# A change to a kernel

A Trainium2 kernel in Tile for eight cores. Each change is traced through the code before it is run; then its result is given, and at the end why.

## The inputs

From the reference program:

~~~python
D_MODEL = 1024
BATCH = 1
SEQ = 1024
DEPTH = 1
MEM_LEN = 256
SB_HEADS = 8
SB_HEAD_DIM = D_MODEL // 16
SB_WIDTH = SB_HEADS * SB_HEAD_DIM
SB_BLOCK = 128
RET_HEADS = 4
RET_QK_DIM = D_MODEL // 8
RET_V_DIM = 2 * RET_QK_DIM
RET_QK_WIDTH = RET_HEADS * RET_QK_DIM
RET_V_WIDTH = RET_HEADS * RET_V_DIM
RET_CHUNK = 128
ROPE_BASE = 10000.0
N_BRANCHES = 2
OFF_SB_Q = 0
OFF_SB_K = OFF_SB_Q + SB_WIDTH
OFF_SB_V = OFF_SB_K + SB_WIDTH
OFF_RET_Q = OFF_SB_V + SB_WIDTH
OFF_RET_K = OFF_RET_Q + RET_QK_WIDTH
OFF_RET_V = OFF_RET_K + RET_QK_WIDTH
OFF_RET_G = OFF_RET_V + RET_V_WIDTH
OFF_GATE = OFF_RET_G + RET_V_WIDTH
IN_WIDTH = OFF_GATE + N_BRANCHES * D_MODEL
MEM_HEADS = 4
MEM_HEAD_DIM = D_MODEL // MEM_HEADS
FFN_HIDDEN = -(-8 * D_MODEL // (3 * 256)) * 256
DN_ALPHA = (2.0 * DEPTH) ** 0.25
DN_BETA = (8.0 * DEPTH) ** -0.25
LN_EPS = 1e-5
kernel_name = "hybrid_stickbreak_retention_deepnorm"
_drawn_inputs = setup_float32
def setup_float32(seed: int = 0) -> dict:
    key = jax.random.key(0)
    ks = jax.random.split(key, 24)
    nrm = lambda k, shape: jax.random.normal(k, shape, jnp.float32)
    def dense(k, fan_in, fan_out, scale=1.0):
        return nrm(k, (DEPTH, fan_in, fan_out)) * (fan_in ** -0.5) * scale
    gain = lambda k: 1.0 + 0.02 * nrm(k, (DEPTH, D_MODEL))
    bias = lambda k, n: 0.02 * nrm(k, (DEPTH, n))
    col_scale = jnp.concatenate([
        jnp.ones((OFF_SB_V,), jnp.float32),
        jnp.full((SB_WIDTH,), DN_BETA, jnp.float32),
        jnp.ones((2 * RET_QK_WIDTH,), jnp.float32),
        jnp.full((RET_V_WIDTH,), DN_BETA, jnp.float32),
        jnp.ones((RET_V_WIDTH + N_BRANCHES * D_MODEL,), jnp.float32)])
    mem_kv_scale = jnp.concatenate([jnp.ones((D_MODEL,), jnp.float32),
                                    jnp.full((D_MODEL,), DN_BETA, jnp.float32)])
    return {
        "x": nrm(ks[0], (BATCH, SEQ, D_MODEL)),
        "mem": nrm(ks[1], (BATCH, MEM_LEN, D_MODEL)),
        "w_in": dense(ks[2], D_MODEL, IN_WIDTH) * col_scale,
        "b_gate": bias(ks[3], N_BRANCHES * D_MODEL),
        "w_sb_o": dense(ks[4], SB_WIDTH, D_MODEL),
        "w_ret_o": dense(ks[5], RET_V_WIDTH, D_MODEL),
        "w_mix_o": dense(ks[6], D_MODEL, D_MODEL, DN_BETA),
        "ln1_g": gain(ks[7]),
        "ln1_b": bias(ks[8], D_MODEL),
        "w_mem_q": dense(ks[9], D_MODEL, D_MODEL),
        "w_mem_kv": dense(ks[10], D_MODEL, 2 * D_MODEL) * mem_kv_scale,
        "w_mem_o": dense(ks[11], D_MODEL, D_MODEL, DN_BETA),
        "ln2_g": gain(ks[12]),
        "ln2_b": bias(ks[13], D_MODEL),
        "w_ffn_in": dense(ks[14], D_MODEL, 2 * FFN_HIDDEN, DN_BETA),
        "w_ffn_out": dense(ks[15], FFN_HIDDEN, D_MODEL, DN_BETA),
        "ln3_g": gain(ks[16]),
        "ln3_b": bias(ks[17], D_MODEL),
    }
def setup_float32(seed=0):
    import zlib
    import numpy as np
    out = dict(_drawn_inputs(seed))
    spreads = {}
    factors = {'b_gate': 38.346,
     'ln1_g': 7.769,
     'ln1_b': 8.092,
     'ln2_g': 7.929,
     'ln2_b': 7.542,
     'ln3_g': 8.162,
     'ln3_b': 8.212}
    for name, (base, spread) in spreads.items():
        noise = np.random.default_rng([zlib.crc32(name.encode()), seed]).standard_normal(out[name].shape)
        drawn = base * np.exp(spread * noise) if base else spread * noise
        out[name] = __import__('jax').numpy.asarray(drawn.astype(out[name].dtype))
    for name, factor in factors.items():
        out[name] = (out[name] * factor).astype(out[name].dtype)
    return out
def setup_inputs():
    return {k: jnp.asarray(v).astype(jnp.bfloat16) for k, v in setup_float32(0).items()}
~~~

## The kernel

This version passes the check below.

~~~python
import math
import ml_dtypes
import numpy as np
import concourse.bass as bass
from concourse import mybir
from concourse.libnrt import PhysicalAddress, get_dma_mask_from_physical, logical_to_physical_core_id
BF = mybir.dt.bfloat16
F32 = mybir.dt.float32
ACT = mybir.ActivationFunctionType
ALU = mybir.AluOpType
AX = mybir.AxisListType
ALPHA = 2.0 ** 0.25
EPS = 1e-5
GROUPS = [list(range(8))]
def input_shard_spec():
    return {}
def _chip(arm):
    base = arm.logical - arm.logical % 8
    return arm.logical % 8, [logical_to_physical_core_id(base + r, arm.node_id_4, trn_type="TRN2") for r in range(8)]
def _engines(src, dsts, per):
    free, got = 0xFFFF, {}
    for d in sorted(dsts, key=lambda d: bin(get_dma_mask_from_physical(src, d)).count("1")):
        ok = [e for e in range(16) if (free & get_dma_mask_from_physical(src, d)) >> e & 1][:per]
        assert len(ok) == per
        got[d] = sum(1 << e for e in ok)
        free &= ~got[d]
    return got
def _send_all(tc, cc, sem, pieces_of):
    for arm in tc.SwitchCoreId([mybir.EngineType.Pool]):
        rank, phys = _chip(arm)
        masks = _engines(phys[rank], phys, 2)
        transfers = []
        for r in range(8):
            pa = PhysicalAddress.from_phys(phys[r])
            transfers.append(bass.RemoteDMATransfer(
                dma_engine_mask=masks[phys[r]],
                pieces=[([a], [bass.Dst(b, rid=pa.rid, pnc=pa.pnc, write_sem=sem.sem)]) for a, b in pieces_of(rank, r)],
            ))
        cc.remote_dma_fused(transfers)
def _send_qk(tc, cc, sem, src, dst):
    for arm in tc.SwitchCoreId([mybir.EngineType.Pool]):
        rank, phys = _chip(arm)
        to = [phys[rank], phys[rank ^ 1]]
        masks = _engines(phys[rank], to, 8)
        cc.remote_dma_fused([bass.RemoteDMATransfer(
            dma_engine_mask=masks[d],
            pieces=[([src], [bass.Dst(dst[:, rank % 2, :], rid=PhysicalAddress.from_phys(d).rid, pnc=PhysicalAddress.from_phys(d).pnc, write_sem=sem.sem)])]) for d in to])
    cc.wait_inc(sem, 16, acquire=[dst[:]])
def _send_pair(tc, cc, sem, pieces):
    for arm in tc.SwitchCoreId([mybir.EngineType.Pool]):
        rank, phys = _chip(arm)
        peer = phys[rank ^ 1]
        pa = PhysicalAddress.from_phys(peer)
        cc.remote_dma_fused([bass.RemoteDMATransfer(
            dma_engine_mask=_engines(phys[rank], [peer], 8)[peer],
            pieces=[([a], [bass.Dst(b, rid=pa.rid, pnc=pa.pnc, write_sem=sem.sem)]) for a, b in pieces])])
    cc.wait_inc(sem, 8, acquire=[b for _, b in pieces])
def _consts():
    bf = ml_dtypes.bfloat16
    i = np.arange(128)
    ident = np.eye(128, dtype=np.float32)
    maskneg = np.where(i[None, :] >= i[:, None], -1e30, 0.0)
    mask01 = (i[None, :] >= i[:, None]).astype(np.float32)
    ones = np.ones((128, 128), np.float32)
    misc = np.concatenate([ident, maskneg, ones / 1024, ones / 256, ], 1).astype(bf)
    half = 64
    inv = (1.0 / (np.float32(10000.0) ** (np.arange(half, dtype=np.float32) / np.float32(half)))).astype(np.float32)
    ang = (np.arange(1024, dtype=np.float32)[:, None] * inv[None, :]).astype(np.float32)
    cos = np.cos(ang).T
    sin = np.sin(ang).T
    rope = np.concatenate([np.concatenate([cos, cos], 0), np.concatenate([sin, -sin], 0)], 1).astype(bf)
    lg = np.log1p(-np.exp2(-5.0 - np.arange(4, dtype=np.float64)))
    pos = np.arange(1024, dtype=np.float64)
    ksc = np.exp(lg[:, None] * (512.0 - pos)[None, :]) * (128.0 ** -0.5)
    ksc = ksc.reshape(4, 8, 128).transpose(0, 2, 1).astype(np.float32)
    isc = np.exp(lg[:, None] * (pos - 512.0)[None, :]).astype(bf)
    dec = np.where(mask01 > 0, np.exp(lg[:, None, None] * (i[None, None, :] - i[None, :, None])), 0.0) * (128.0 ** -0.5)
    return misc, rope, ksc, isc, dec.astype(np.float32)
def kernel(tc, ins, outs):
    nc = tc.nc
    out = outs[0]
    misc_np, rope_np, ksc_np, isc_np, dec_np = _consts()
    misc_d = nc.inline_tensor(misc_np, name="c_misc")
    rope_d = nc.inline_tensor(rope_np, name="c_rope")
    ksc_d = nc.inline_tensor(ksc_np, name="c_ksc")
    isc_d = nc.inline_tensor(isc_np, name="c_isc")
    dec_d = nc.inline_tensor(dec_np, name="c_dec")
    PE, AC = mybir.EngineType.PE, mybir.EngineType.Activation
    x = ins["x"][0]
    mem = ins["mem"][0]
    w_in = ins["w_in"][0]
    kt = lambda w: w.rearrange("(k p) c -> p k c", p=128)
    w_in_k = kt(w_in)
    pid = nc.sync.partition_id()
    head2 = pid // 2
    half = pid % 2
    tl = tc.sbuf_pool(name="tl", bufs=1)
    ra = tc.sbuf_pool(name="ringA", bufs=10)
    pp = tc.psum_pool(name="ps", bufs=1)
    with tl as tl, ra as ringA, pp as psp, tc.manual_schedule(engines={PE, AC, mybir.EngineType.SP, mybir.EngineType.Pool}):
        def ps(shape, dt=F32, tag="g", bufs=4):
            return psp.tile(shape, dt, name="ps", tag=tag, bufs=bufs)
        def slot(ring):
            return ring.tile([128, 8, 512], BF, name="wr", tag="wr")
        def load_cols(ring, w_k, c0, n=512):
            t = slot(ring)
            nc.sync.dma_start(out=t[:, :, 0:n], in_=w_k[:, :, c0:c0 + n])
            return t
        def load_after(ins_, load):
            tc.add_manual_dep(load.ins, ins_.ins.name, mybir.DependencyInfo(mybir.DependencyClass.Sync, mybir.DependencyReason.DATA), reason="an exchange first")
        def copy(e, out, in_):
            return nc.scalar.copy(out, in_) if e == "A" else nc.vector.tensor_copy(out, in_)
        def transpose_rows(dst, src, e):
            p = ps([128, 8, 128], BF, "t", 2)
            for k in range(8):
                nc.tensor.transpose(p[:, k, :], src[:, k * 128:(k + 1) * 128], ident)
            return copy(e, dst, p[:])
        def lin1(w, src, mn=4):
            p = ps([128, 4, 128])
            for m in range(mn):
                for k in range(8):
                    nc.tensor.matmul(p[:, m, :], w[:, k, m * 128:(m + 1) * 128], src[:, k, :], start=k == 0, stop=k == 7)
            return p
        def linT(dst_fn, wch, src, kn=8):
            for hf in range(len(wch)):
                p = ps([128, 4, 128])
                for m in range(4):
                    for k in range(kn):
                        nc.tensor.matmul(p[:, m, :], wch[hf][:, k, m * 128:(m + 1) * 128], src[:, k, :], start=k == 0, stop=k == kn - 1)
                dst_fn(hf, p)
        nc.scalar.preload_act_table_set("sigmoid_and_others")
        sbT = tl.tile([128, 4, 128], BF, name="sbT")
        rtT = tl.tile([128, 8, 128], BF, name="rtT")
        kv = tl.tile([128, 8, 512], BF, name="kv")
        gate = tl.tile([128, 16, 128], BF, name="gate")
        sg = tl.tile([128, 8, 128], BF, name="sg")
        xoT = tl.tile([128, 8, 128], BF, name="xoT")
        vT = tl.tile([128, 2], F32, name="vT")
        nbg = tl.tile([128, 1], F32, name="nbg")
        epsc = tl.tile([128, 1], F32, name="epsc")
        nc.gpsimd.memset(epsc[:], EPS)
        epsa = tl.tile([128, 1], F32, name="epsa")
        nc.gpsimd.memset(epsa[:], EPS / ALPHA ** 2)
        ln3 = tl.tile([128, 2, 1024], BF, name="ln3")
        misc = tl.tile([128, 4, 128], BF, name="misc")
        ident, maskneg, mean1024, mean256 = (misc[:, i, :] for i in range(4))
        send_kv = tl.tile([128, 512], BF, name="send_kv")
        IA = 1.0 / ALPHA
        with tc.sbuf_pool(name="p1", bufs=1) as p1:
            wgc = [p1.tile([128, 8, 128], BF, name="wgc%d" % t) for t in range(3)]
            xT = p1.tile([128, 8, 1024], BF, name="xT")
            wsbqk = p1.tile([128, 8, 2, 64], BF, name="wsbqk")
            wvv = p1.tile([128, 8, 192], BF, name="wvv")
            wrqk = p1.tile([128, 8, 128], BF, name="wrqk")
            krow = p1.tile([128, 8, 128], BF, name="krow")
            idle = krow[:, 0:4, :].rearrange("p a b -> p (a b)")
            nc.vector.memset(idle, 0.0)
            pw = ps([128, 512])
            def warm0(n):
                for _ in range(n):
                    nc.tensor.matmul(pw[:], idle[:, 0:128], idle, start=True, stop=True)
            warm0(13)
            def xT_in(r, n):
                nc.sync.dma_start_transpose(out=xT[:, :, r:r + n], in_=x[r:r + n, :])
            xT_in(0, 256)
            pid_a = nc.scalar.partition_id()
            for t in range(2):
                nc.scalar.dma_start(out=wsbqk[:, :, t, :], in_=w_in_k[:, :, bass.ds(pid_a * 64 + t * 512, 64)])
            nc.scalar.dma_start(out=wvv[:, :, 0:64], in_=w_in_k[:, :, bass.ds(pid_a * 64 + 1024, 64)])
            nc.scalar.dma_start(out=wvv[:, :, 64:192], in_=w_in_k[:, :, bass.ds(pid_a * 128 + 2560, 128)])
            nc.sync.dma_start(out=misc[:], in_=misc_d[:, :].rearrange("p (a b) -> p a b", b=128))
            xT_in(256, 256)
            xT_in(512, 256)
            xT_in(768, 256)
            nc.sync.dma_start(out=wrqk[:], in_=w_in_k[:, :, bass.ds(head2 * 128 + half * 512 + 1536, 128)])
            rope = p1.tile([128, 2, 1024], BF, name="rope")
            nc.sync.dma_start(out=rope[:], in_=rope_d[:, :].rearrange("p (a b) -> p a b", a=2))
            nc.sync.dma_start_transpose(out=xoT[:], in_=x[bass.ds(pid * 128, 128), :])
            mslot = slot(ringA)
            wmkv = mslot[:, 0:4, :].rearrange("p a b -> p (a b)").rearrange("p (k t c) -> p k t c", k=8, t=2)
            memT = mslot[:, 4:8, :].rearrange("p a b -> p (a b)").rearrange("p (k c) -> p k c", k=8)
            nc.sync.dma_start_transpose(out=memT, in_=mem[:, :])
            w_mkv_k = kt(ins["w_mem_kv"][0])
            for t in range(2):
                nc.sync.dma_start(out=wmkv[:, :, t, :], in_=w_mkv_k[:, :, bass.ds(pid * 128 + t * 1024, 128)])
            isc = p1.tile([128, 1024], BF, name="isc")
            nc.sync.dma_start(out=isc[:], in_=isc_d[bass.ds(head2, 1), :].broadcast_to([128, 1024]))
            dec = p1.tile([128, 128], F32, name="dec")
            nc.sync.dma_start(out=dec[:], in_=dec_d[bass.ds(head2, 1), :, :].rearrange("o p c -> (o p) c"))
            ksc = p1.tile([128, 8], F32, name="ksc")
            nc.sync.dma_start(out=ksc[:], in_=ksc_d[bass.ds(head2, 1), :, :].rearrange("o p c -> (o p) c"))
            def load_gc(t):
                return nc.sync.dma_start(out=wgc[t][:], in_=w_in_k[:, :, bass.ds(pid * 128 + 3584 + t * 1024, 128)])
            load_gc(0)
            load_gc(1)
            vecs = tl.tile([2, 128], BF, name="vecs")
            nc.sync.dma_start(out=vecs[0:2, :], in_=ins["b_gate"][0].rearrange("(t a b) -> t a b", t=2, b=128)[:, bass.ds(pid, 1), :].rearrange("t o b -> (t o) b"))
            qT = p1.tile([128, 1024], BF, name="qT")
            kT = p1.tile([128, 1024], BF, name="kT")
            nc.gpsimd.memset(qT[64:128, :], 0.0)
            nc.gpsimd.memset(kT[64:128, :], 0.0)
            vsb = p1.tile([128, 8, 64], BF, name="vsb")
            vrt = p1.tile([128, 8, 128], BF, name="vrt")
            def QK(r, n):
                p = ps([128, 512])
                for k in range(8):
                    nc.tensor.matmul(p[:, 0:n], wsbqk[:, k, :, :], xT[:, k, r:r + n], start=k == 0, stop=k == 7)
                nc.vector.tensor_scalar(qT[0:64, r:r + n], p[0:64, 0:n], 0.125, None, ALU.mult)
                nc.scalar.copy(kT[0:64, r:r + n], p[64:128, 0:n])
            def VV(r):
                p = ps([128, 2, 256])
                for j in range(2):
                    for k in range(8):
                        nc.tensor.matmul(p[:, j, 0:192], xT[:, k, (r + j) * 128:(r + j + 1) * 128], wvv[:, k, :], start=k == 0, stop=k == 7)
                nc.vector.tensor_copy(vsb[:, r:r + 2, :], p[:, :, 0:64])
                nc.scalar.copy(vrt[:, r:r + 2, :], p[:, :, 64:192])
            send_sb = p1.tile([64, 8, 128], BF, name="send_sb")
            send_rt = p1.tile([128, 8, 128], BF, name="send_rt")
            send_g = p1.tile([128, 3, 1024], BF, name="send_g")
            send_qk = p1.tile([128, 1024], BF, name="send_qk")
            W, WT = {}, {}
            def Z(i):
                K = (i + 1) * 128
                beta = p1.tile([128, 1024], BF, name="beta", bufs=3)
                rem = p1.tile([128, 1024], F32, name="rem", bufs=3)
                for c in range(0, K, 512):
                    n = min(512, K - c)
                    last = c + n == K
                    p = ps([128, 512], F32, "z", 2)
                    nc.tensor.matmul(p[:, 0:n], qT[:, i * 128:(i + 1) * 128], kT[:, c:c + n], start=True, stop=not last)
                    if last:
                        nc.tensor.matmul(p[:, n - 128:n], ident, maskneg, start=False, stop=True)
                    nc.scalar.activation(rem[:, c:c + n], p[:, 0:n], ACT.Sigmoid, scale=-1.0)
                    nc.scalar.activation(beta[:, c:c + n], p[:, 0:n], ACT.Sigmoid)
                R = p1.tile([128, 1024], BF, name="R", bufs=3)
                nc.gpsimd.memset(R[:, K - 1:K], 1.0)
                nc.vector.tensor_tensor_scan(R[:, K - 2::-1], rem[:, K - 1:0:-1], rem[:, K - 1:0:-1], 1.0, ALU.mult, ALU.min)
                if i < 4 or i > 5:
                    nc.gpsimd.tensor_tensor(beta[:, 0:K], beta[:, 0:K], R[:, 0:K], ALU.mult)
                else:
                    nc.vector.tensor_tensor(beta[:, 0:K], beta[:, 0:K], R[:, 0:K], ALU.mult)
                W[i] = beta
            def T(i, e):
                p = ps([128, 8, 128], BF, "t", 2)
                for j in range(i + 1):
                    nc.tensor.transpose(p[:, j, :], W[i][:, j * 128:(j + 1) * 128], ident)
                wT = p1.tile([128, 8, 128], BF, name="wT", bufs=2)
                WT[i] = wT
                return copy(e, wT[:, 0:i + 1, :], p[:, 0:i + 1, :])
            def PV(i):
                po = ps([64, 128])
                for j in range(i + 1):
                    nc.tensor.matmul(po[:], vsb[:, j, :], WT[i][:, j, :], start=j == 0, stop=j == i)
                nc.vector.tensor_copy(send_sb[:, i, :], po[:])
            rqk = p1.tile([128, 2, 1024], BF, name="rqk")
            rq, rk = rqk[:, 0, :], rqk[:, 1, :]
            rqs = p1.tile([128, 1024], BF, name="rqs")
            def RP(c):
                sl = slice(c * 512, (c + 1) * 512)
                p = ps([128, 512])
                for k in range(8):
                    nc.tensor.matmul(p[:], wrqk[:, k, :], xT[:, k, sl], start=k == 0, stop=k == 7)
                raw = p1.tile([128, 512], BF, name="rraw", bufs=2)
                nc.scalar.copy(raw[:], p[:])
                ta = p1.tile([128, 512], BF, name="ra", bufs=2)
                tb = p1.tile([128, 512], BF, name="rb", bufs=2)
                nc.vector.tensor_tensor(tb[0:64, :], raw[64:128, :], rope[64:128, 1, sl], ALU.mult)
                nc.vector.tensor_tensor(tb[64:128, :], raw[0:64, :], rope[0:64, 1, sl], ALU.mult)
                nc.vector.tensor_tensor(ta[:], raw[:], rope[:, 0, sl], ALU.mult)
                return nc.vector.tensor_tensor(send_qk[:, sl], ta[:], tb[:], ALU.add)
            def RQS():
                nc.vector.tensor_tensor(rqs[:], rq, isc[:], ALU.mult)
            st = p1.tile([128, 8, 128], BF, name="st")
            state = p1.tile([128, 7, 128], BF, name="state")
            def KR():
                p = ps([128, 8, 128], BF, "t", 2)
                for j in range(7):
                    nc.tensor.transpose(p[:, j, :], rk[:, j * 128:(j + 1) * 128], ident)
                nc.vector.tensor_tensor(krow[:, 0:7, :], p[:, 0:7, :], ksc[:, 0:7].unsqueeze(2).broadcast_to([128, 7, 128]), ALU.mult)
            def SD(h):
                p = ps([128, 4, 128])
                for a in range(4):
                    n = h * 4 + a
                    nc.tensor.matmul(p[:, a, :], rk[:, n * 128:(n + 1) * 128], rq[:, n * 128:(n + 1) * 128], start=True, stop=True)
                nc.vector.tensor_tensor(st[:, h * 4:h * 4 + 4, :], p[:], dec[:].unsqueeze(1).broadcast_to([128, 4, 128]), ALU.mult)
            def SN():
                sums = p1.tile([128, 1024], F32, name="rem", bufs=3)
                sn = sums[:].rearrange("p (n c) -> p n c", c=128)
                for h in range(2):
                    ns = range(4) if h == 0 else range(4, 7)
                    p = ps([128, 4, 128])
                    for n in ns:
                        nc.tensor.matmul(p[:, n % 4, :], krow[:, n, :], vrt[:, n, :], start=True, stop=True)
                    for n in ns:
                        if n:
                            nc.vector.tensor_tensor(sn[:, n, :], p[:, n % 4, :], sn[:, n - 1, :], ALU.add)
                        else:
                            nc.vector.tensor_copy(sn[:, 0, :], p[:, 0, :])
                return sn
            def ST(sn):
                nc.scalar.copy(state[:], sn[:, 0:7, :])
            def RO(h):
                p = ps([128, 4, 128])
                for a in range(4):
                    n = h * 4 + a
                    nc.tensor.matmul(p[:, a, :], vrt[:, n, :], st[:, n, :], start=True, stop=n == 0)
                    if n:
                        nc.tensor.matmul(p[:, a, :], state[:, n - 1, :], rqs[:, n * 128:(n + 1) * 128], start=False, stop=True)
                return copy("AV"[h], send_rt[:, h * 4:h * 4 + 4, :], p[:])
            def MK():
                p = ps([128, 512])
                for k in range(8):
                    nc.tensor.matmul(p[:, 0:256], wmkv[:, k, 0, :], memT[:, k, :], start=k == 0, stop=k == 7)
                for m in range(2):
                    for k in range(8):
                        nc.tensor.matmul(p[:, 256 + m * 128:384 + m * 128], memT[:, k, m * 128:(m + 1) * 128], wmkv[:, k, 1, :], start=k == 0, stop=k == 7)
                return nc.scalar.copy(send_kv[:], p[:])
            def VECS():
                pv = ps([128, 64], BF, "t", 2)
                nc.tensor.transpose(pv[:, 0:2], vecs[:], ident[0:2, 0:2])
                nc.vector.tensor_copy(vT[:], pv[:, 0:2])
                nc.vector.tensor_scalar(nbg[:], pv[:, 1:2], -1.0, None, ALU.mult)
            def rstd_of(dst, var, eps):
                nc.scalar.activation(dst, var, ACT.Ln, bias=eps[:])
                nc.scalar.activation(dst, dst, ACT.Exp, scale=-0.5)
            def residual(src, third=None):
                p = [ps([128, 512], F32, "z", 2) for _ in range(2)]
                if third:
                    p = [(p[0], 0, 512), (p[1], 512, 256), (ps([128, 512], F32, third, {"t": 2, "g": 4}[third]), 768, 256)]
                else:
                    p = [(p[0], 0, 512), (p[1], 512, 512)]
                return p
            def residual_mm(p, src, cs):
                for b, c0, n in (p[c] for c in cs):
                    for m in range(n // 128):
                        nc.tensor.matmul(b[:, m * 128:(m + 1) * 128], src[:, c0 // 128 + m, :], ident, start=m == 0, stop=False, skip_group_check=True)
            def head_norm():
                rt2 = p1.tile([128, 8, 128], BF, name="beta", bufs=3)
                nc.vector.tensor_tensor(rt2[:], rtT[:], rtT[:], ALU.mult)
                pm = ps([128, 4, 128])
                pq = ps([128, 4, 128])
                for src, p in ((rtT, pm), (rt2, pq)):
                    for h in range(4):
                        for e in range(2):
                            nc.tensor.matmul(p[:, h, :], mean256, src[:, 2 * h + e, :], start=e == 0, stop=e == 1)
                var = p1.tile([128, 8, 128], F32, name="rem", bufs=3)
                msq = var[:, 4:8, :]
                rs = p1.tile([128, 8, 128], BF, name="R", bufs=3)
                tn = p1.tile([128, 8, 128], BF, name="R", bufs=3)
                e2 = lambda a: a.rearrange("p (h e) c -> p h e c", e=2)
                bc2 = lambda a: a.unsqueeze(2).broadcast_to([128, 2, 2, 128])
                def half_of(hf):
                    h2, h4 = slice(2 * hf, 2 * hf + 2), slice(4 * hf, 4 * hf + 4)
                    nc.scalar.activation(msq[:, h2, :], pm[:, h2, :], ACT.Square)
                    nc.vector.tensor_tensor(var[:, h2, :], pq[:, h2, :], msq[:, h2, :], ALU.subtract)
                    nc.scalar.activation(var[:, h2, :], var[:, h2, :], ACT.Ln, bias=epsc[:])
                    nc.scalar.activation(rs[:, h2, :], var[:, h2, :], ACT.Exp, scale=-0.5)
                    nc.vector.tensor_tensor(e2(tn[:, h4, :]), e2(rtT[:, h4, :]), bc2(pm[:, h2, :]), ALU.subtract)
                    nc.vector.tensor_tensor(tn[:, h4, :], tn[:, h4, :], sg[:, h4, :], ALU.mult)
                    nc.vector.tensor_tensor(e2(rtT[:, h4, :]), e2(tn[:, h4, :]), bc2(rs[:, h2, :]), ALU.mult)
                return half_of
            def GT(t, cs=(0, 1)):
                for c in cs:
                    sl = slice(c * 512, (c + 1) * 512)
                    p = ps([128, 512])
                    for k in range(8):
                        nc.tensor.matmul(p[:], wgc[t][:, k, :], xT[:, k, sl], start=k == 0, stop=k == 7)
                    if t == 2 and c:
                        e = p1.tile([128, 512], F32, name="sgt")
                        nc.scalar.activation(e[:], p[:], ACT.Exp, bias=nbg[:], scale=-1.0)
                        nc.scalar.activation(e[:], e[:], ACT.Ln, bias=1.0)
                        nc.scalar.activation(send_g[:, t, sl], e[:], ACT.Exp, scale=-1.0)
                    elif t:
                        nc.scalar.activation(send_g[:, t, sl], p[:], ACT.Sigmoid, bias=vT[:, t - 1:t])
                    else:
                        e = p1.tile([128, 512], F32, name="sgt")
                        nc.scalar.activation(e[:], p[:], ACT.Sigmoid)
                        nc.vector.tensor_tensor(send_g[:, t, sl], p[:], e[:], ALU.mult)
            QK(0, 256); warm0(1); Z(0); VV(0); QK(256, 256); Z(1); VV(2); Z(2); Z(3); QK(512, 256); T(0, "V"); QK(768, 256); T(1, "A"); VV(4)
            ca = tc.collective(replica_groups=GROUPS, shared_outs=[rqk[:], kv[:], sbT[:], rtT[:], sg[:], gate[:]], sems=6)
            cc = ca.__enter__()
            token = tl.tile([1, 1], F32, name="token")
            def sent():
                return nc.gpsimd.memset(token[:], 0.0)
            rows = lambda r: slice(r * 128, (r + 1) * 128)
            Z(7); PV(0); T(2, "V"); PV(1); T(3, "A"); RP(0); PV(2); Z(6); RP(1)
            _send_qk(tc, cc, cc.sems[2], send_qk[:], rqk)
            load_after(sent(), load_gc(2))
            wsbo_t = slot(ringA)
            wsbo = wsbo_t[:].rearrange("p (k h) c -> p k (h c)", h=2)
            nc.sync.dma_start(out=wsbo, in_=kt(ins["w_sb_o"][0]))
            PV(3); Z(5); VV(6); MK(); T(7, "A"); Z(4); GT(0, (0,)); KR(); RQS(); GT(0, (1,))
            _send_all(tc, cc, cc.sems[3], lambda rank, r: [(send_g[:, 0, rows(r)], sg[:, rank, :])])
            cc.wait_inc(cc.sems[3], 16, acquire=[sg[:]])
            w_ro, w_mix, w_mq, w_mo = (kt(ins[n][0]) for n in ("w_ret_o", "w_mix_o", "w_mem_q", "w_mem_o"))
            wro = [slot(ringA) for i in range(2)]
            load_after(sent(), nc.sync.dma_start(out=wro[0][:], in_=w_ro[:, :, 0:512]))
            nc.sync.dma_start(out=wro[1][:], in_=w_ro[:, :, 512:1024])
            PV(7); sn = SN(); T(6, "A"); SD(0); VECS(); SD(1); GT(1, (0,)); T(5, "A"); PV(6); ST(sn); T(4, "A"); PV(5); RO(0); PV(4); RO(1)
            _send_all(tc, cc, cc.sems[1], lambda rank, r: [
                (send_rt[:, r, :], rtT[:, rank, :]),
                (send_sb[:, r, :], sbT[(rank % 2) * 64:(rank % 2) * 64 + 64, rank // 2, :])])
            cc.wait_inc(cc.sems[1], 16, acquire=[sbT[:], rtT[:]])
            wmix = [slot(ringA) for i in range(2)]
            load_after(sent(), nc.sync.dma_start(out=wmix[0][:], in_=w_mix[:, :, 0:512]))
            GT(1, (1,)); GT(2, (0,))
            _send_all(tc, cc, cc.sems[4], lambda rank, r: [(send_g[:, 1, rows(r)], gate[:, rank, :])])
            cc.wait_inc(cc.sems[4], 16, acquire=[gate[:, 0:8, :]])
            load_after(sent(), nc.sync.dma_start(out=wmix[1][:], in_=w_mix[:, :, 512:1024]))
            nc.scalar.preload_act_table_set("natural_log_exp_and_others")
            px = residual(xoT, "t")
            residual_mm(px, xoT, range(3))
            half_norm = head_norm()
            half_norm(0)
            GT(2, (1,))
            half_norm(1)
            _send_all(tc, cc, cc.sems[5], lambda rank, r: [(send_g[:, 2, rows(r)], gate[:, 8 + rank, :])])
            cc.wait_inc(cc.sems[5], 16, acquire=[gate[:, 8:16, :]])
            _send_all(tc, cc, cc.sems[0], lambda rank, r: [(send_kv[:], kv[:, rank, :])])
            cc.wait_inc(cc.sems[0], 16, acquire=[kv[:]])
            kv_sent = sent()
            ca.__exit__(None, None, None)
        with tc.sbuf_pool(name="tl2", bufs=1, reuse_waits="tile") as tl2, tc.sbuf_pool(name="ringB", bufs=7, reuse_waits="tile") as ringB:
            def a2(name):
                return tl2.tile([128, 8, 128], BF, name=name, tag="a2", bufs=6)
            def f2(name, shape):
                return tl2.tile(shape, F32, name=name, tag="f2" + str(math.prod(shape) // 65536), bufs=3)
            hT = tl2.tile([128, 2, 11, 128], BF, name="hT")
            def load_gb(i):
                g = tl2.tile([128, 1024], BF, name="gain", bufs=2)
                nc.sync.dma_start(out=g[:], in_=ins["ln%d_g" % i][0].partition_broadcast(128))
                b = tl2.tile([8, 128], BF, name="bias", bufs=2)
                nc.sync.dma_start(out=b[:], in_=ins["ln%d_b" % i][0].rearrange("(a b) -> a b", b=128))
                return g, b
            wmq = [slot(ringA) for i in range(2)]
            gb1 = load_gb(1)
            load_after(kv_sent, nc.sync.dma_start(out=wmq[0][:], in_=w_mq[:, :, 0:512]))
            nc.sync.dma_start(out=wmq[1][:], in_=w_mq[:, :, 512:1024])
            wmo = [load_cols(ringA, w_mo, i * 512) for i in range(2)]
            w_fi_k = kt(ins["w_ffn_in"][0])
            order = [ringB] * 7 + [ringA] * 2
            wfi = []
            def load_fi(g):
                n = 256 if g < 5 else 128
                t = slot(order[g])
                wfi.append(t)
                return [nc.sync.dma_start(out=t[:, :, a * n:(a + 1) * n], in_=w_fi_k[:, :, bass.ds(half * 1408 + a * 2816 + g * 256, n)]) for a in range(2)][0]
            gb2 = load_gb(2)
            for g in range(4):
                load_fi(g)
            mi = a2("mi")
            y_sb = tl2.tile([128, 8, 128], F32, name="ysb", tag="f4", bufs=1)
            def sb_out(hf, p):
                ss = slice(hf * 4, hf * 4 + 4)
                if hf == 0:
                    nc.vector.scalar_tensor_tensor(y_sb[:, ss, :], p[:], IA, gate[:, ss, :], ALU.mult, ALU.mult)
                    return
                nc.scalar.activation(y_sb[:, ss, :], p[:], ACT.Copy, scale=IA)
                nc.gpsimd.tensor_tensor(y_sb[:, ss, :], y_sb[:, ss, :], gate[:, ss, :], ALU.mult)
            linT(sb_out, [wsbo[:, :, 0:512], wsbo[:, :, 512:1024]], sbT, kn=4)
            def ret_out(hf, p):
                t = f2("rot", [128, 4, 128])
                for q in range(2):
                    s = slice(q * 2, q * 2 + 2)
                    ss = slice(hf * 4 + q * 2, hf * 4 + q * 2 + 2)
                    nc.vector.scalar_tensor_tensor(t[:, s, :], p[:, s, :], IA, gate[:, 8 + ss.start:8 + ss.stop, :], ALU.mult, ALU.mult)
                    nc.vector.tensor_tensor(mi[:, ss, :], y_sb[:, ss, :], t[:, s, :], ALU.add)
            def warm(n):
                p = ps([128, 512])
                for _ in range(n):
                    nc.tensor.matmul(p[:], ident, misc[:, 0:4, :], start=True, stop=True)
            def rows_mm(p, wch, src, ks, cs=None, last=False):
                for k in ks:
                    for c in cs or range(len(p)):
                        b, c0, n = p[c]
                        nc.tensor.matmul(b[:, 0:n], src[:, k, :], wch[c0 // 512][:, k, c0 % 512:c0 % 512 + n], start=False, stop=last and k == ks[-1], skip_group_check=True)
            def ln_stats(p, st6):
                mv = tl2.tile([128, 2], F32, name="mv")
                nc.vector.bn_aggr(mv[:], st6[:])
                rs = tl2.tile([128, 1], F32, name="rs3")
                rstd_of(rs[:], mv[:, 1:2], epsa)
                return mv, rs
            def rows_ln(dst, p, wch, src, ks, gb):
                st6 = tl2.tile([128, len(p), nc.vector.BN_STATS_DIM], F32, name="st6_%d" % len(p))
                yg = a2("yg")
                yr = yg[:].rearrange("p a b -> p (a b)")
                gain, bias = gb
                for c, (b, c0, n) in enumerate(p):
                    rows_mm(p, wch, src, ks, (c,), True)
                    nc.vector.bn_stats(st6[:, c, :], b[:, 0:n])
                    cs = slice(c0, c0 + n)
                    nc.scalar.copy(yr[:, cs], b[:, 0:n])
                    nc.gpsimd.tensor_tensor(yr[:, cs], yr[:, cs], gain[:, cs], ALU.mult)
                t = [ps([128, 2, 128], F32, *a) for a in (("g", 4), ("z", 2), ("t", 2), ("z", 2))]
                ch = lambda a, k: a[:, k * 128:(k + 1) * 128]
                TORD = (0, 2, 1, 3)
                for q in TORD:
                    for m in range(2):
                        nc.tensor.matmul(t[q][:, m, :], bias[:], ident[0:8, 2 * q + m:2 * q + m + 1].broadcast_to([8, 128]), start=m == 0, stop=False, skip_group_check=True)
                mv, rs = ln_stats(p, st6)
                ds = tl2.tile([128, 128], BF, name="ds")
                im = tl2.tile([128, 128], BF, name="im")
                dm = tl2.tile([128, 128], BF, name="dm")
                nc.vector.tensor_scalar(im[:], ident, mv[:, 0:1], -1.0, ALU.mult, ALU.mult)
                nc.vector.tensor_scalar(ds[:], ident, rs[:, 0:1], None, ALU.mult)
                nc.scalar.activation(dm[:], im[:], ACT.Copy, scale=rs[:, 0:1])
                for q in TORD:
                    for m in range(2):
                        nc.tensor.matmul(t[q][:, m, :], yg[:, 2 * q + m, :], ds[:], start=False, stop=False, skip_group_check=True)
                    for m in range(2):
                        nc.tensor.matmul(t[q][:, m, :], ch(gain, 2 * q + m), dm[:], start=False, stop=True, skip_group_check=True)
                    copy("VVAA"[q], dst[:, 2 * q:2 * q + 2, :], t[q][:])
            KORD = (0, 1, 4, 5, 2, 3, 6, 7)
            def cols_mm(banks, per, w_of, src, after, order=KORD):
                M = len(banks) * per
                for k in order[:4]:
                    for m in range(M):
                        nc.tensor.matmul(banks[m // per][:, m % per, :], w_of(m, k), src[:, k, :], start=k == 0 and m % per == 0, stop=False, skip_group_check=True)
                for m in range(M):
                    for k in order[4:]:
                        nc.tensor.matmul(banks[m // per][:, m % per, :], w_of(m, k), src[:, k, :], start=False, stop=k == order[-1], skip_group_check=True)
                    after(m)
            pr = [ps([128, 4, 128]) for _ in range(2)]
            cols_mm(pr, 4, lambda m, k: wro[m // 4][:, k, (m % 4) * 128:(m % 4 + 1) * 128], rtT, lambda m: ret_out(m // 4, pr[m // 4]) if m % 4 == 3 else None)
            x1T = a2("x1T")
            rows_ln(x1T, px, wmix, mi, range(8), gb1)
            mq = a2("mq")
            P = a2("P")[:].rearrange("p (a b) c -> p a (b c)", b=2)
            pT = a2("pT")[:].rearrange("p (a b) c -> p a b c", b=2)
            oT = a2("oT")
            mx = tl2.tile([128, 4], F32, name="mx")
            nmx = tl2.tile([128, 4], F32, name="nmx")
            sm = tl2.tile([128, 4], F32, name="sm")
            rc = tl2.tile([128, 4], F32, name="rc")
            def scores(h):
                p = ps([128, 256])
                for d in range(2):
                    nc.tensor.matmul(p[:], mq[:, 2 * h + d, :], kv[:, 2 * h + d, 0:256], start=d == 0, stop=d == 1)
                hs = slice(h, h + 1)
                nc.vector.reduce_max(mx[:, hs], p[:], AX.X)
                nc.vector.tensor_scalar(nmx[:, hs], mx[:, hs], -0.0625, None, ALU.mult)
                pe = f2("pe", [128, 256])
                nc.scalar.activation(pe[:], p[:], ACT.Exp, bias=nmx[:, hs], scale=0.0625, accum_out=sm[:, hs])
                nc.vector.reciprocal(rc[:, hs], sm[:, hs])
                nc.vector.tensor_scalar(P[:, h, :], pe[:], rc[:, hs], None, ALU.mult)
            def probs_t(h):
                p = ps([128, 2, 128], BF, "t", 2)
                for m in range(2):
                    nc.tensor.transpose(p[:, m, :], P[:, h, m * 128:(m + 1) * 128], ident)
                copy("VVAA"[h], pT[:, h, :, :], p[:])
            def mem_o(h):
                p = ps([128, 2, 128])
                for e in range(2):
                    for m in range(2):
                        nc.tensor.matmul(p[:, e, :], kv[:, 2 * h + e, 256 + m * 128:384 + m * 128], pT[:, h, m, :], start=m == 0, stop=m == 1)
                if h % 2:
                    nc.scalar.activation(oT[:, 2 * h:2 * h + 2, :], p[:], ACT.Copy, scale=IA)
                else:
                    nc.vector.tensor_scalar(oT[:, 2 * h:2 * h + 2, :], p[:], IA, None, ALU.mult)
            mqp = [ps([128, 2, 128]) for _ in range(4)]
            def mq_out(m):
                if m % 2:
                    copy("AV"[m // 2 % 2], mq[:, m - 1:m + 1, :], mqp[m // 2][:])
                if m in (3, 5):
                    scores((m - 3) // 2)
            cols_mm(mqp, 2, lambda m, k: wmq[m // 4][:, k, (m % 4) * 128:(m % 4 + 1) * 128], x1T, mq_out)
            px = residual(x1T, "g")
            scores(2)
            residual_mm(px, x1T, (0,))
            scores(3)
            probs_t(0)
            residual_mm(px, x1T, (1, 2))
            probs_t(1)
            mem_o(0)
            probs_t(2)
            mem_o(1)
            probs_t(3)
            rows_mm(px, wmo, oT, (0, 1))
            mem_o(2)
            rows_mm(px, wmo, oT, (2,))
            mem_o(3)
            rows_mm(px, wmo, oT, (3, 4))
            x2T = a2("x2T")
            rows_ln(x2T, px, wmo, oT, (5, 6, 7), gb2)
            xpT = a2("xpT")
            got = [tl2.tile([128, 512], BF, name="got%d" % c) for c in range(2)]
            evs = [slot(ringA) for _ in range(2)]
            ev = [evs[c // 2][:].rearrange("p a b -> p (a b)")[:, (c % 2) * 2048:(c % 2 + 1) * 2048].rearrange("p (r f) -> p r f", r=8) for c in range(4)]
            cx = tc.collective(replica_groups=GROUPS, shared_outs=[xpT[:], got[0][:], got[1][:], evs[0][:], evs[1][:]], sems=7)
            cc = cx.__enter__()
            _send_pair(tc, cc, cc.sems[0], [(x2T[:], xpT[:])])
            load_after(sent(), load_fi(4))
            load_fi(5)
            wfo = []
            for g in range(3):
                n = 4 if g < 2 else 3
                t = slot(order[6 + g])
                tv = t[:].rearrange("p (a h) c -> p a (h c)", h=2)
                nc.sync.dma_start(out=tv[:, 0:n, :], in_=ins["w_ffn_out"][0][bass.ds(half * 1408 + g * 512, n * 128), :].rearrange("(k p) c -> p k c", p=128))
                wfo.append(tv)
            nc.sync.dma_start(out=ln3[:, 0, :], in_=ins["ln3_g"][0].partition_broadcast(128))
            nc.sync.dma_start(out=ln3[:, 1, :], in_=ins["ln3_b"][0].partition_broadcast(128))
            def ffn_act(o, g, p, n=2):
                t = tl2.tile([128, 2, 128], F32, name="fsi", bufs=2)
                nc.scalar.activation(t[:, 0:n, :], p[:, 0:n, :], ACT.Silu)
                nc.vector.scalar_tensor_tensor(hT[:, o, 2 * g:2 * g + n, :], t[:, 0:n, :], IA, p[:, n:2 * n, :], ALU.mult, ALU.mult)
            nc.scalar.preload_act_table_set("silu_and_others")
            for o, src in ((0, x2T), (1, xpT)):
                pf = [ps([128, 4, 128]) for _ in range(2)]
                cols_mm(pf, 4, lambda m, k: wfi[m // 4][:, k, (m % 4) * 128:(m % 4 + 1) * 128], src, lambda m: ffn_act(o, m // 4, pf[m // 4]) if m % 4 == 3 else None)
                for g in range(2, 6):
                    ffn_act(o, g, lin1(wfi[g], src, 4 if g < 5 else 2), 2 if g < 5 else 1)
            nc.scalar.preload_act_table_set("natural_log_exp_and_others")
            py = residual(x2T, "t")
            residual_mm(py, x2T, range(3))
            pp_ = [ps([128, 512]) for _ in range(2)]
            part = [tl2.tile([128, 512], BF, name="part%d" % c) for c in range(2)]
            def ffn_out(o, p, ks, first, last):
                b, c0, n = p
                for k in ks:
                    nc.tensor.matmul(b[:, 0:n], hT[:, o, k, :], wfo[k // 4][:, k % 4, c0:c0 + n], start=first and k == 0, stop=last and k == ks[-1], skip_group_check=True)
            for c in range(2):
                ffn_out(1, (pp_[c], c * 512, 512), range(11), True, True)
                cs = slice(c * 512, (c + 1) * 512)
                copy("VA"[c], part[c][:], pp_[c][:])
                _send_pair(tc, cc, cc.sems[1 + c], [(part[c][:], got[c][:])])
            st6 = tl2.tile([128, 4, nc.vector.BN_STATS_DIM], F32, name="st6q")
            Q = [slice(q * 256, q * 256 + 256) for q in range(4)]
            pq_ = lambda q: py[0][0][:, Q[q]] if q < 2 else py[q - 1][0][:, 0:256]
            ffn_out(0, py[0], range(11), False, False)
            for q in (2, 3):
                ffn_out(0, py[q - 1], range(4), False, False)
            nc.tensor.matmul(py[0][0][:], ident, got[0][:], start=False, stop=True, skip_group_check=True)
            for q in range(2):
                nc.vector.bn_stats(st6[:, q, :], pq_(q))
            for q in (2, 3):
                nc.tensor.matmul(pq_(q), ident, got[1][:, Q[q - 2]], start=False, stop=False, skip_group_check=True)
                ffn_out(0, py[q - 1], range(4, 11), False, True)
                nc.vector.bn_stats(st6[:, q, :], pq_(q))
            mv, rs3 = ln_stats(py, st6)
            yo = a2("yo")[:].rearrange("p a b -> p (a b)")
            nmr = tl2.tile([128, 1], F32, name="nmr")
            yz = tl2.tile([128, 256], F32, name="yz")
            nc.vector.scalar_tensor_tensor(yz[:], pq_(0), mv[:, 0:1], ln3[:, 0, Q[0]], ALU.subtract, ALU.mult)
            nc.vector.scalar_tensor_tensor(nmr[:], mv[:, 0:1], -1.0, rs3[:], ALU.mult, ALU.mult)
            nc.vector.scalar_tensor_tensor(yo[:, Q[0]], yz[:], rs3[:, 0:1], ln3[:, 1, Q[0]], ALU.mult, ALU.add)
            for q in (1, 2, 3):
                yn = tl2.tile([128, 256], BF, name="yn", bufs=2)
                nc.scalar.activation(yn[:], pq_(q), ACT.Identity, scale=rs3[:, 0:1], bias=nmr[:, 0:1])
                nc.vector.tensor_tensor(yn[:], yn[:], ln3[:, 0, Q[q]], ALU.mult)
                nc.vector.tensor_tensor(yo[:, Q[q]], yn[:], ln3[:, 1, Q[q]], ALU.add)
            for arm in tc.SwitchCoreId([mybir.EngineType.Pool]):
                rank, phys = _chip(arm)
                if rank == 0:
                    n = sum(bin(get_dma_mask_from_physical(phys[r], phys[0])).count("1") for r in range(1, 8))
                    for c in range(4):
                        cc.wait_inc(cc.sems[3 + c], n, acquire=[ev[c]])
                else:
                    pa = PhysicalAddress.from_phys(phys[0])
                    for c in range(4):
                        cc.remote_dma_fused([bass.RemoteDMATransfer(
                            dma_engine_mask=get_dma_mask_from_physical(phys[rank], phys[0]),
                            pieces=[([yo[:, Q[c]]], [bass.Dst(ev[c][:, rank, :], rid=pa.rid, pnc=pa.pnc, write_sem=cc.sems[3 + c].sem)])])])
            cx.__exit__(None, None, None)
            with tc.If(pid == 0):
                own = lambda c: nc.sync.dma_start(out=out[0, 0:128, Q[c]], in_=yo[:, Q[c]])
                for c in range(3):
                    own(c)
                for c in range(4):
                    nc.sync.dma_start(out=out[0].rearrange("(r p) f -> p r f", p=128)[:, 1:8, Q[c]], in_=ev[c][:, 1:8, :])
                    if c == 0:
                        own(3)
~~~

## The check

Each version is built for the chip and then run in the instruction-level simulator with its race detector on. The run must end, and the outputs must be finite and agree with the reference within bounds. A version can fail by a data race, a semaphore race, a deadlock, NaN or inf, wrong values, a read of memory that it has not written, or a refusal by the build. The simulator fills memory that was never written with NaN and refuses most reads of bytes that still belong to an earlier tile. Tile gives a tile its slot at its first write; tiles of one tag take their slots in the order in which the code first writes them, while other ready work may be reordered; a deadlock over slots is found when the kernel is built. The race detector takes semaphore waits and drains, with what follows from them, as order. Queue order serves between TensorE's matmuls and transposes, except in the row-tile case below; on another engine it does not order a compute instruction's write after an earlier compute instruction's read, whatever the distance. It also counts as data races, when nothing orders them, two engines on one PSUM bank and 32-partition quadrant, reads included; two matmuls from different row tiles of one tiling mode into one bank and quadrant; and two Pool instructions in which different Q7 cores both read or both write the same 16 partitions, the cores being counted from each operand's start partition. A wait on an engine's compute instruction covers its earlier compute instructions. Most reads of SBUF or PSUM bytes last written under another tensor's name are refused, padding included.

## Change 1, to the kernel above

~~~diff
--- before.py
+++ after.py
@@ -480,20 +480,25 @@
                 rs = tl2.tile([128, 1], F32, name="rs3")
                 rstd_of(rs[:], mv[:, 1:2], epsa)
                 return mv, rs
-            def rows_ln(dst, p, wch, src, ks, gb):
+            def rows_ln(dst, p, wch, src, ks0, ks, gb):
                 st6 = tl2.tile([128, len(p), nc.vector.BN_STATS_DIM], F32, name="st6_%d" % len(p))
                 yg = a2("yg")
                 yr = yg[:].rearrange("p a b -> p (a b)")
                 gain, bias = gb
+                def scaled(c):
+                    b, c0, n = p[c]
+                    nc.vector.tensor_tensor(yr[:, c0:c0 + n], b[:, 0:n], gain[:, c0:c0 + n], ALU.mult)
                 for c, (b, c0, n) in enumerate(p):
-                    rows_mm(p, wch, src, ks, (c,), True)
+                    rows_mm(p, wch, src, ks if c else ks0, (c,), True)
                     nc.vector.bn_stats(st6[:, c, :], b[:, 0:n])
-                    cs = slice(c0, c0 + n)
-                    nc.scalar.copy(yr[:, cs], b[:, 0:n])
-                    nc.gpsimd.tensor_tensor(yr[:, cs], yr[:, cs], gain[:, cs], ALU.mult)
-                t = [ps([128, 2, 128], F32, *a) for a in (("g", 4), ("z", 2), ("t", 2), ("z", 2))]
+                    if c == 0:
+                        nc.scalar.copy(yr[:, 0:n], b[:, 0:n])
+                        nc.gpsimd.tensor_tensor(yr[:, 0:n], yr[:, 0:n], gain[:, 0:n], ALU.mult)
+                    if c == 1:
+                        scaled(c)
+                t = [ps([128, 2, 128], F32, *a) for a in (("t", 2), ("z", 2), ("g", 4), ("z", 2))]
                 ch = lambda a, k: a[:, k * 128:(k + 1) * 128]
-                TORD = (0, 2, 1, 3)
+                TORD = (2, 0, 3, 1)
                 for q in TORD:
                     for m in range(2):
                         nc.tensor.matmul(t[q][:, m, :], bias[:], ident[0:8, 2 * q + m:2 * q + m + 1].broadcast_to([8, 128]), start=m == 0, stop=False, skip_group_check=True)
@@ -502,6 +507,7 @@
                 im = tl2.tile([128, 128], BF, name="im")
                 dm = tl2.tile([128, 128], BF, name="dm")
                 nc.vector.tensor_scalar(im[:], ident, mv[:, 0:1], -1.0, ALU.mult, ALU.mult)
+                scaled(2)
                 nc.vector.tensor_scalar(ds[:], ident, rs[:, 0:1], None, ALU.mult)
                 nc.scalar.activation(dm[:], im[:], ACT.Copy, scale=rs[:, 0:1])
                 for q in TORD:
@@ -510,12 +516,12 @@
                     for m in range(2):
                         nc.tensor.matmul(t[q][:, m, :], ch(gain, 2 * q + m), dm[:], start=False, stop=True, skip_group_check=True)
                     copy("VVAA"[q], dst[:, 2 * q:2 * q + 2, :], t[q][:])
-            KORD = (0, 1, 4, 5, 2, 3, 6, 7)
+            KORD = (4, 5, 0, 1, 6, 7, 2, 3)
             def cols_mm(banks, per, w_of, src, after, order=KORD):
                 M = len(banks) * per
                 for k in order[:4]:
                     for m in range(M):
-                        nc.tensor.matmul(banks[m // per][:, m % per, :], w_of(m, k), src[:, k, :], start=k == 0 and m % per == 0, stop=False, skip_group_check=True)
+                        nc.tensor.matmul(banks[m // per][:, m % per, :], w_of(m, k), src[:, k, :], start=k == order[0] and m % per == 0, stop=False, skip_group_check=True)
                 for m in range(M):
                     for k in order[4:]:
                         nc.tensor.matmul(banks[m // per][:, m % per, :], w_of(m, k), src[:, k, :], start=False, stop=k == order[-1], skip_group_check=True)
@@ -523,7 +529,7 @@
             pr = [ps([128, 4, 128]) for _ in range(2)]
             cols_mm(pr, 4, lambda m, k: wro[m // 4][:, k, (m % 4) * 128:(m % 4 + 1) * 128], rtT, lambda m: ret_out(m // 4, pr[m // 4]) if m % 4 == 3 else None)
             x1T = a2("x1T")
-            rows_ln(x1T, px, wmix, mi, range(8), gb1)
+            rows_ln(x1T, px, wmix, mi, range(8), range(8), gb1)
             mq = a2("mq")
             P = a2("P")[:].rearrange("p (a b) c -> p a (b c)", b=2)
             pT = a2("pT")[:].rearrange("p (a b) c -> p a b c", b=2)
@@ -579,9 +585,9 @@
             mem_o(2)
             rows_mm(px, wmo, oT, (2,))
             mem_o(3)
-            rows_mm(px, wmo, oT, (3, 4))
+            rows_mm(px, wmo, oT, (3, 4, 5), (0,))
             x2T = a2("x2T")
-            rows_ln(x2T, px, wmo, oT, (5, 6, 7), gb2)
+            rows_ln(x2T, px, wmo, oT, (6, 7), range(3, 8), gb2)
             xpT = a2("xpT")
             got = [tl2.tile([128, 512], BF, name="got%d" % c) for c in range(2)]
             evs = [slot(ringA) for _ in range(2)]
~~~

### Trace

1. The diff, hunk by hunk.
 - a. `rows_ln` gains `ks0`. `scaled(c)` is new: a VectorE product of PSUM bank `p[c]` and `gain` into `yr`. Chunk 0 keeps the ScalarE copy and Pool product, chunk 1 uses `scaled(1)`, and chunk 2 is postponed.
 - b. The `t` tags go from (g, z, t, z) to (t, z, g, z), and `TORD` from (0, 2, 1, 3) to (2, 0, 3, 1).
 - c. `scaled(2)` sits between the writes of `im` and `ds`.
 - d. `KORD` becomes (4, 5, 0, 1, 6, 7, 2, 3), and the start flag in `cols_mm` tests `k == order[0]`.
 - e. The first call passes `range(8)` twice.
 - f. Before the second call, k = 3, 4, 5 go to bank 0 only. The call then gets `ks0=(6, 7)` and `ks=range(3, 8)`.

2. Contraction coverage, second call. Is any k missing or doubled in a bank? `rows_mm(px, wmo, oT, (0, 1))` and `(2,)` reach all three entries. `(3, 4, 5), (0,)` reaches entry 0, since the tuple `(0,)` is truthy in `cs or range(len(p))`. In `rows_ln`, c=0 runs 6, 7, so entry 0 has 0..7 once each. For c=1 the set is 3..7 on top of 0, 1, 2: again eight, each once. Entry 2 is the same. In the first call no `rows_mm` comes before, and each entry gets `range(8)`. The sums are complete.

3. Stop flags there. `last and k == ks[-1]` gives stop at k=7 for every entry in both calls. The pre-call `rows_mm` has `last=False`. Starts come from `residual_mm`, where m == 0 clears the bank's bits and each later column overwrites on a clear bit. The matmuls in `rows_mm` then find their bits set and add.

4. Is `oT[:, 5, :]` written before k=5 is read? `mem_o(2)` writes `oT[:, 4:6, :]` and is issued before the new call. Chunks 6 and 7 come from `mem_o(3)`, ahead of `rows_ln`. Every producer is traced before its reader, so a dependency exists.

5. Legality of `scaled`. The inputs are `b[:, 0:n]` in PSUM (fp32) and `gain[:, c0:c0+n]` in SBUF (bf16), with a bf16 SBUF output. The Trainium skill's PSUM page allows VectorE one tensor input from PSUM, and there is exactly one. All operands start at partition 0, and only one input lies in SBUF, so the two-SBUF-input hang has no first instruction here. Shapes: c=1 is 256 columns at 512, c=2 is 256 at 768, for both sides.

6. Does `yr` get every column before PE reads it? Columns 0:512 come from ScalarE and then Pool in place, 512:768 from `scaled(1)`, 768:1024 from `scaled(2)`. PE reads `yg[:, 2q+m, :]`: q=2 takes chunks 4, 5 (columns 512:768), q=0 takes 0, 1, q=3 takes 6, 7 (768:1024), q=1 takes 2, 3. All the `yg` matmuls are in the second `TORD` loop, which is traced after `scaled(2)`. The read-after-write edge exists for each. The three writers touch disjoint columns except for the ScalarE-Pool pair, which has a true dependency.

7. Bank sharing. `p[0]` is read by `bn_stats` on VectorE and by the ScalarE copy, a same-bank pair on two engines that Tile serializes within a tensor. `p[1]` and `p[2]` are now read by VectorE alone, which removes two such pairs. PE's writes come first and the VectorE reads follow by dependency.

8. Slots, first call. The z tag has 2 slots, held by px[0] and px[1]; the t tag has 2, one held by px[2]. First writes follow `TORD`: t[2] in g, t[0] in t, t[3] in z, t[1] in z.
 - t[3] needs a z slot: px[0]'s last accessors are `bn_stats(0)` and the copy, both fed by PE work already issued.
 - t[1] needs the other: px[1]'s last accessors are `bn_stats(1)` and `scaled(1)`, also traced earlier.
 - t[0] needs a t slot while px[2] is still held for `scaled(2)`. The second slot's last tenants are `T(4)`'s transposes and their like, evacuated by `copy` before px[2].
 No bias matmul waits on `scaled(2)`, so PE's fixed order closes no cycle.

9. Could the postponed `scaled(2)` block in the second call, where px[2] is in g? g has 4 slots. px[2] holds one, and four `mem_o` tiles pass through the remaining three. The slots come from a free pool, so the long-lived tile blocks only its own. t[2] takes a slot freed by a `mem_o` evacuation. t[0] takes a t slot freed by a `probs_t` copy. `scaled(2)` needs only PE's k=7 for entry 2 and `gain`, neither of which waits on t. It is satisfied without any later matmul.

10. Release of the t tiles. `copy("VVAA"[q], ...)` reads each after its last gain matmul. Next tenants: `mqp` needs all four g slots, and t[2] is drained by the ScalarE copy whose matmuls precede `cols_mm`. The later `residual(x1T, "g")` takes z slots, freed by the q=3 and q=1 copies. After the second call, `pf` and `py` find the same. px[2] itself is released by `scaled(2)`.

11. `a2` tag, 6 slots. First writes: mi, yg, x1T, mq, P, pT, then oT over mi, yg over the first yg, then x2T. This order is unchanged, because chunk 0's copy still writes `yg` first. The postponed part only writes inside the same lifetime.

12. `cols_mm` by hand, per=4, M=8. k=4, m=0: start true, since `order[0]` is 4, and the bank's bits are cleared. m=1, 2, 3 with k=4: start false, clear bits, overwrite. m=4: start true in the second bank. k=5, 0, 1: add. With k=0 the old test `k == 0` would have cleared the bank midway, but the test was changed with the order. Second loop: k=6, 7, 2, 3 with stop at 3. The set {4,5,0,1,6,7,2,3} is all eight. For `mqp`, per=2, M=8: starts at m=0, 2, 4, 6 with k=4, one per bank. No printed caller passes its own `order`.

13. Sources read in the new order. `rtT[:, 4:8, :]` comes from `half_norm(1)`, traced before; `x1T`, `x2T` and `xpT` have all their writes traced before the loop, and each matmul depends on the write of the chunk it reads. For `xpT` the wait inside `_send_pair` acquires all of `x`'s partner tile. The fetch order alters timing and the order of the additions, not which products are summed. Could `scores` read unfinished `mq`? In `mq_out(3)`, `scores(0)` still comes after both columns' stops and the copy of `mq[:, 2:4]`; `scores(0)` reads chunks 0, 1. Written.

14. Bias and variance terms. `t[q]` gets bias with start at m=0, then `yg·ds`, then `gain·dm`, with index q consistent in all three and in `dst[:, 2*q:2*q+2, :]`. Numerically, chunks 1 and 2 are rounded to bf16 once instead of twice, which brings the result nearer the reference. `im`, `ds` and `dm` do not depend on `scaled(2)`.

15. Closures: `scaled` unpacks its own `b, c0, n`, so the loop variables do not leak into the call after the loop. Both call sites pass seven arguments.

16. Weighing: no fault was found. The riskiest new access is the late VectorE read of px[2] while PE opens four tiles. It is closed by the tag list `("t", 2), ("z", 2), ("g", 4), ("z", 2)`, which asks for no slot that px[2] must give up. The next riskiest is the reordered K loop, closed by `start=k == order[0] and m % per == 0`. The forecast is that the version passes.

Verdict before the run: it passes the check (chance of passing: 94 in 100).

### Result

The version passed the check.

## Why change 1 passed

A near version read memory that it had not written, or went out of bounds:

~~~text
concourse.bass_interp.WorkerFailure: Worker process crashed during simulation: 1 (exit code 1), 2 (exit code 1), 3 (exit code 1), 4 (exit code 1), 5 (exit code 1), 6 (exit code 1), 7 (exit code 1), 8 (exit code 1)
Worker 1 raised RuntimeError: Attempt to read data for psum tensor ps_3947 (id: 62) accessed memory that's potentially conflicting with
- ps_2796 (line 102, id: 58)
(The other workers' errors are in this exception's `raised`, and on stderr.)
~~~

From that version to this one:

~~~diff
--- before.py
+++ after.py
@@ -522,5 +522,5 @@
                 for k in order[:4]:
                     for m in range(M):
-                        nc.tensor.matmul(banks[m // per][:, m % per, :], w_of(m, k), src[:, k, :], start=k == 0 and m % per == 0, stop=False, skip_group_check=True)
+                        nc.tensor.matmul(banks[m // per][:, m % per, :], w_of(m, k), src[:, k, :], start=k == order[0] and m % per == 0, stop=False, skip_group_check=True)
                 for m in range(M):
                     for k in order[4:]:
~~~

The riskiest edit is the new `KORD = (4, 5, 0, 1, 6, 7, 2, 3)`. `cols_mm` is the first writer of fresh PSUM tiles, so its first matmul in each bank must carry `start`. `start=k == order[0] and m % per == 0` gives it to k=4: at m=0 and 4 for `per=4`, and at m=0, 2, 4, 6 for `per=2`. The other columns find their bits clear and overwrite, then k=5, 0, 1, 6, 7, 2, 3 add. This is the PSUM page's rule: one `first_mm` clears a bank's bits for the quadrants written, and a matmul without it adds where the bit is set.

The near version kept `k == 0`. There k=4 opens the bank without `start`, so it accumulates onto bytes and bits of an earlier tile. The message says this: reading `ps_3947` touches memory conflicting with `ps_2796`. Likely `ps_3947` is a `cols_mm` bank; the message does not name the call. Had it run on, k=0 at the bank's first column would have cleared the bits, and every column of the bank would have lost k=4 and 5 (not run).

The delayed `scaled(2)` is safe too: it is traced before the `yg` matmuls, its bank `p[2]` stays allocated until then, and `rows_mm` still gives each bank k=0 to 7 once.

On a chip. No chip run of this version is shown, and a pass in the simulator leaves that open.

The trace in hindsight. The forecast was right. Step 12 decided it, running the start flag for both `per` values. Step 12 describes the old test only as clearing the bank midway; the near run stopped on the other effect, k=4 accumulating on an earlier tile's bytes before any `start`. The pass settles the doubts of steps 8 and 9 about slots during the late `scaled(2)` for the build and simulator, and those of steps 2 and 14 about sums and rounding within the check's bounds. Steps 8, 9 and 11 guess which earlier tile's slot is reused; no printed line fixes this.

To carry over. To a PSUM accumulation that is the first writer of its bank and interleaves the bank's columns, as in `cols_mm`, this applies: when a change permutes its contraction order, check that `start` follows the first k actually issued in each bank, and only that one, for every caller's bank layout.
